# A change to a kernel

A Trainium2 kernel in raw Bass. Each change is traced through the code before it is run; then its result is given, and at the end why.

## The inputs

From the reference program:

~~~python
D_MODEL = 1024
BATCH = 1
SEQ = 512
DEPTH = 1
CHUNK = 64
N_META = 16
META_PAD = (CHUNK - N_META % CHUNK) % CHUNK
RMS_EPS = 1e-6
GLA_HEADS = 4
GLA_DK = D_MODEL // 8
GLA_DV = D_MODEL // 4
GLA_GATE_RANK = 16
GLA_GATE_NORM = 16.0
GLA_QK = GLA_HEADS * GLA_DK
GLA_VW = GLA_HEADS * GLA_DV
SSD_D_INNER = 2 * D_MODEL
SSD_HEADDIM = 64
SSD_HEADS = SSD_D_INNER // SSD_HEADDIM
SSD_GROUPS = 4
SSD_HPG = SSD_HEADS // SSD_GROUPS
SSD_STATE = 128
SSD_CONV = 4
SSD_BC = SSD_GROUPS * SSD_STATE
SSD_XBC = SSD_D_INNER + 2 * SSD_BC
PEER_HEADS = 8
PEER_N_KEYS = 128
PEER_N_EXPERTS = PEER_N_KEYS * PEER_N_KEYS
PEER_KEY_DIM = 256
PEER_HALF = PEER_KEY_DIM // 2
PEER_TOPK = 16
PEER_BLOCK = 256
IN_SPLITS = (GLA_QK, GLA_QK, GLA_VW, GLA_VW, GLA_GATE_RANK, SSD_D_INNER, SSD_XBC, SSD_HEADS, D_MODEL, D_MODEL)
IN_WIDTH = GLA_QK * 2 + GLA_VW * 2 + GLA_GATE_RANK + SSD_D_INNER + SSD_XBC + SSD_HEADS + 2 * D_MODEL
MIX_W = D_MODEL
HEAD_DIM = 64
ATTN_W = MIX_W // 2
def setup_inputs(seed=0):
    out = dict(first_inputs(seed))
    for name, value in second_inputs(seed + 1).items():
        if name != "x":
            out[name + "_2"] = value
    return out
def setup_inputs(seed=0):
    import zlib
    import numpy as np
    out = dict(_drawn_inputs(seed))
    spreads = {}
    factors = {'attn_sinks_2': 5.375,
     'mix_post_norm_2': 3.501,
     'ffn_pre_norm_2': 3.547,
     'conv_b_2': 6.953,
     'ffn_post_norm_2': 4.627}
    for name, (base, spread) in spreads.items():
        noise = np.random.default_rng([zlib.crc32(name.encode()), seed]).standard_normal(out[name].shape)
        drawn = base * np.exp(spread * noise) if base else spread * noise
        out[name] = __import__('jax').numpy.asarray(drawn.astype(out[name].dtype))
    for name, factor in factors.items():
        out[name] = (out[name] * factor).astype(out[name].dtype)
    return out
~~~

## The kernel

This version passes the check below. Parts that the changes do not touch are left out, as marked.

~~~python
from contextlib import ExitStack
import numpy as np
import concourse.bass as bass
from concourse import mybir
F32 = mybir.dt.float32
F32R = mybir.dt.float32r
U32 = mybir.dt.uint32
ALU = mybir.AluOpType
ACT = mybir.ActivationFunctionType
AX = mybir.AxisListType.X
P = 128
D = 1024
KD = D // P
SEQ = 512
META = 16
L = META + SEQ
NB = SEQ // P
CH = 64
EPS = 1e-6
RING = 4
# ... lines 21 to 23 left out
PEER_HEADS, KEYS, TOPK = 8, 128, 16
# ... lines 25 to 33 left out
    at, out = 0, {}
# ... lines 35 to 77 left out
        self.banks = ctx.enter_context(nc.psum_tensor("banks", [P, 8, 512], F32))
# ... lines 79 to 81 left out
    def sems(self, phase, names):
        self.in_use += [self.nc.alloc_semaphore(name=f"{phase}_{n}") for n in names.split()]
        return self.in_use[-len(names.split()):]
# ... lines 85 to 93 left out
    def const(self, name):
        if name in CONST2_AT:
            a, b = CONST2_AT[name]
            return self.consts2[:, a:b]
        a, b = CONST_AT[name]
        return self.consts[:, a:b]
# ... lines 100 to 114 left out
def norm_phase(k, name, src, dst, weight, groups, tiles, n, add=None):
# ... lines 116 to 119 left out
    with ExitStack() as ctx:
# ... lines 121 to 126 left out
        with nc.Block() as block:
# ... lines 128 to 156 left out
            def _(dve):
                nc.vector.memset(eps[:], EPS).then_inc(scaled, 1)
                done = 1
# ... lines 160 to 178 left out
def product3(nc, to, w, x, start, stop):
    nc.tensor.matmul(to, w[0], x[0], start=start, stop=False)
    nc.tensor.matmul(to, w[0], x[1], start=False, stop=False)
    return nc.tensor.matmul(to, w[1], x[0], start=False, stop=stop)
def split_phase(k, name, src, pair, tiles):
    nc = k.nc
    high_done, low_done = k.sems(name, "high_done low_done")
    high, low = pair
    with nc.Block() as block:
        @block.scalar
        def _(act):
            for t in range(tiles):
                nc.scalar.activation(high[:, t, :], src[:, t, :], ACT.Copy).then_inc(high_done, 1)
        @block.vector
        def _(dve):
# ... lines 194 to 200 stand in the diff
    U = RING
    assert mt % U == 0
    raws = RING if kt <= KD else 2
    per = 4 if halves == 1 else 2
    product, psum_read, gate_out, written, high_done, low_done = k.sems(
# ... lines 206 to 210 left out
    with ExitStack() as ctx:
        def sb(nm, shape, dt=F32):
            return ctx.enter_context(nc.sbuf_tensor(f"{name}_{nm}", shape, dt))
        raw = sb("raw", [P, raws, kt * P])
        high, low = sb("high", [P, 2, kt * P], F32R), sb("low", [P, 2, kt * P], F32R)
        temp = sb("t", [P, 2, n]) if gated else None
        temp2 = sb("t2", [P, n]) if finish == "gate_add" else None
# ... lines 218 to 223 stand in the diff
        def split_source(engine, op, tiles, done):
            if source is not None:
                for t in tiles:
                    engine.wait_ge(x_high, t + 1)
                    op(x[1][:, t, :], source[:, t, :], x[0][:, t, :].bitcast(F32), ALU.subtract).then_inc(done, 1)
        with nc.Block() as block:
# ... lines 230 to 233 left out
            def _(sp):
                with sp.Fori(0, mt // U) as g:
                    for r in range(U):
                        sp.wait_ge(low_done, g * U + (r + 1))
                        sp.dma_start(raw[:, r % raws, :],
                                     w_dram[bass.ds(g * U + r, 1), :, at:at + kt * P].rearrange("a p n -> (a p) n")
                                     ).then_inc(w_in[r % raws], 16)
# ... lines 241 to 246 stand in the diff
                with pe.Fori(0, mt // U) as g:
                    for r in range(U):
                        pe.wait_ge(low_done, g * U + (r + 1 + raws))
                        pe.wait_ge(psum_read, g * U + (r + 1))
                        for c in range(kt):
# ... lines 252 to 278 left out
            def _(dve):
# ... lines 280 to 285 left out
                def turn(g, first):
                    for r in range(U):
                        split(dve, g, r)
                        if r:
                            finish_tile(dve, g, r - 1)
                        elif not first:
                            finish_tile(dve, g - 1, U - 1)
# ... lines 293 to 298 left out
            def _(act):
# ... lines 300 to 306 left out
                for first, end, f in ((0, split_at, func), (split_at, mt // U, ACT.Silu)):
                    if first == end:
                        continue
                    with act.Fori(first, end) as g:
                        for r in range(U):
                            act.wait_ge(product, g * U + (r + 3))
                            if gated:
                                act.wait_ge(gate_out, g * U + (r + 1))
# ... lines 315 to 321 stand in the diff
    return slice(META + b * P, META + (b + 1) * P)
def small_products_phase(k, name, hn, w_low, low, w_dt, dt_raw):
    nc = k.nc
    done, evicted = k.sems(name, "done evicted")
# ... lines 326 to 352 left out
def gla_phase(k, name, hn, low, gate_w, wq, wk, wv, o):
# ... lines 354 to 360 left out
    with ExitStack() as ctx:
        def sb(n, shape):
            return ctx.enter_context(nc.sbuf_tensor(f"{name}_{n}", shape, F32))
        raw = sb("raw", [P, 4, KD * P])
        high, low_w = (ctx.enter_context(nc.sbuf_tensor(f"{name}_{n}", [P, 4, KD * P], F32R)) for n in ("high", "low"))
# ... lines 366 to 373 left out
        S = sb("S", [P, 8, GLA_DV])
        B = k.banks
        ident, tri = k.const("ident"), k.const("tri16")
# ... lines 377 to 379 left out
        def state_bank(c):
            if c == 0:
                return B[:, 1, 0:256]
            bank, at = 4 + 2 * ((c - 1) % 2) + (c - 1) // 4, ((c - 1) // 2 % 2) * 256
# ... lines 384 to 545 left out
    B = k.banks
    (biased, abs_done, u_done, v, neg, sums, diff, e_diff, exps) = k.sems(
        name, "biased abs_done u_done v neg sums diff e_diff exps")
# ... lines 549 to 551 left out
        def sb(nm):
            return ctx.enter_context(nc.sbuf_tensor(f"{name}_{nm}", [P, n], F32))
# ... lines 554 to 561 left out
                def step(ins):
                    ins.then_inc(v, 1)
                    done[0] += 1
                    dve.wait_ge(v, done[0])
# ... lines 566 to 619 left out
    B = k.banks
    T, H, HD = 6, SSD_HPG, SSD_HD
# ... lines 622 to 629 left out
        def sb(n, shape):
            return ctx.enter_context(nc.sbuf_tensor(f"{name}_{n}", shape, F32))
        raw_w = sb("raw_w", [P, 3, KD * P])
        high, low_w = (ctx.enter_context(nc.sbuf_tensor(f"{name}_{n}", [P, 2, KD * P], F32R)) for n in ("high", "low"))
        cw, dg = sb("cw", [P, T, 5]), sb("dg", [P, 4])
        xd, raw, acc = spare[:, 0:4, :], spare[:, 4:6, :], spare[:, 6:8, :]
# ... lines 636 to 639 left out
        S, decay = sb("S", [P, 4, H * HD]), sb("decay", [P, H * HD])
        yt = sb("yt", [P, 2, H * HD])
        ident = k.const("ident")
# ... lines 643 to 899 left out
                            split(g + 1, b - NB + 2)
                    add_skip(NB)
# ... lines 902 to 949 stand in the diff
                def store_part(half, part):
                    if part == 0:
                        sp.wait_ge(copied, (half + 1) * GROUPS)
                    r = slice(part * KEYS_PART, (part + 1) * KEYS_PART)
                    sp.dma_start(w_dram[r, :, half * HALF:(half + 1) * HALF].rearrange("i j n -> j i n"), out[:, r, :]
# ... lines 955 to 961 stand in the diff
                        if last + 4 <= t < last + 8:
                            for part in (2 * (t - last - 4), 2 * (t - last - 4) + 1):
                                store_part(half, part)
# ... lines 965 to 976 stand in the diff
                with sp.Fori(1, TILES // RING) as g:
                    for r in range(RING):
                        sp.wait_ge(a_full, g * RING + (r + 1 - RING))
                        others(g, r, 0)
                        sp.wait_ge(v_low, g * RING + (r + 1 - RING))
                        sp.dma_start(raw[:, r, :], v[bass.ds((g * RING + r) * P, P), :]).then_inc(raw_in[r], 16)
            @program.tensor
            def _(pe):
                def score(b):
# ... lines 986 to 992 stand in the diff
                    pe.wait_ge(hot_done, n + 1)
                    if n >= 2:
                        pe.wait_ge(copied, n - 1)
                    for i in range(PER):
                        last = nc.tensor.matmul(B[:, 2 + n % 2, i * P:(i + 1) * P], cols[:, n % 2, i, :], rws[:, n % 2, i, :],
                                                start=True, stop=True)
# ... lines 999 to 1008 stand in the diff
                score(0)
# ... lines 1010 to 1022 stand in the diff
                            spread(groups[c // 2])
# ... lines 1024 to 1035 stand in the diff
                for r in range(RING):
                    pe.wait_ge(v_low, r + 1)
                    pe.wait_ge(a_low, r + 1)
                    down(r, r == 0, False)
                with pe.Fori(1, TILES // RING - 1) as g:
                    for r in range(RING):
                        pe.wait_ge(v_low, g * RING + (r + 1))
                        pe.wait_ge(a_low, g * RING + (r + 1))
                        down(r, False, False)
                for t in range(TILES - RING, TILES):
# ... lines 1046 to 1056 stand in the diff
                    if t >= 2:
                        act.wait_ge(u_done, t - 1)
                    nc.scalar.activation(high[:, t % 2, :], raw[:, t % RING, :], ACT.Copy).then_inc(u_high, 1)
                def copy_out(n):
# ... lines 1061 to 1064 left out
                    i = (n % GROUPS) * PER
                    nc.scalar.activation(out[:, :, i:i + PER], B[:, 2 + n % 2, :].rearrange("p (t n) -> p n t", t=PER), ACT.Copy
                                         ).then_inc(copied, 1)
                def softmax_exp(b):
# ... lines 1069 to 1082 stand in the diff
                scores_copy(0)
# ... lines 1084 to 1093 stand in the diff
                    if t + 2 < TILES:
                        high_part(t + 2)
                    for n in groups[-1:]:
                        copy_out(n)
                    finish(t)
                    if 1 <= t + 1 < NB:
                        scores_copy(t + 1)
                def split(g, r, first):
                    act.wait_ge(raw_in[r], g * 16 + (16 * TILES // RING + 16))
                    if first and r < 2:
                        act.wait_ge(u_done, TILES - 1 + r)
                    else:
                        act.wait_ge(v_done, g * RING + (r - 1))
# ... lines 1107 to 1112 stand in the diff
                    for r in range(RING):
# ... lines 1114 to 1188 stand in the diff
                    if n >= 2:
                        dve.wait_ge(spread_done, n - 1)
                    four = slice(n * PER, (n + 1) * PER)
                    nc.vector.tensor_tensor(cols[:, n % 2], iota.unsqueeze(1).to_broadcast([P, PER, P]),
                                            chosen[:, 1, four].unsqueeze(2).to_broadcast([P, PER, P]), ALU.is_equal)
                    for i in range(PER):
                        at = slice(n * PER + i, n * PER + i + 1)
# ... lines 1196 to 1206 stand in the diff
                    if first and r < 2:
                        dve.wait_ge(a_stored[r], 16 * TILES // 2)
                    else:
                        dve.wait_ge(a_low, g * RING + (r - 1))
                        dve.wait_ge(a_high, g * RING + (r - 1))
                    nc.vector.tensor_tensor(A[:, r % 2, :], es[:, r, :], ws[:, r, :], ALU.mult).then_inc(a_full, 1)
                    dve.wait_ge(v_high, g * RING + (r + 1))
                    nc.vector.tensor_tensor(low[:, r % 2, :], raw[:, r, :], high[:, r % 2, :].bitcast(F32), ALU.subtract
                                            ).then_inc(v_low, 1)
# ... lines 1216 to 1227 stand in the diff
    nc = k.nc
    B = k.banks
    done, out, high_done, low_done = k.sems(name, "done out high_done low_done")
    w_in = k.sems(name, "w_in0 w_in1")
    W = 2 * P
    PARTS = w_dram.shape[2] // W
    with ExitStack() as ctx:
        raw = ctx.enter_context(nc.sbuf_tensor(f"{name}_raw", [P, 2, KD, W], F32))
        w = [ctx.enter_context(nc.sbuf_tensor(f"{name}_{n}", [P, 2, KD, W], F32R)) for n in ("high", "low")]
        with nc.Block() as block:
# ... lines 1238 to 1269 left out
            def _(act):
                act.wait_ge(done, 1)
                nc.scalar.activation(key[:], B[:, 0, :], ACT.Copy).then_inc(out, 1)
                for j in range(PARTS):
                    act.wait_ge(done, j + 2)
                    n, at = (P, 0) if j == 0 else (W, P + (j - 1) * W)
# ... lines 1276 to 1279 left out
def token_mixers_phase(k, name, q, key, value, sinks, out, rq, rkey, gate, rout):
    nc = k.nc
    B = k.banks
    SC, R_SC = A_HD ** -0.5, P ** -0.5
    (q_tile, scored, masked, max_done, exp_done, inv, normed, turned, turned_out, o_done, o_out, sunk) = k.sems(
        name, "q_tile scored masked max_done exp_done inv normed turned turned_out o_done o_out sunk")
# ... lines 1286 to 1292 left out
    with ExitStack() as ctx:
        def sb(n, shape):
            return ctx.enter_context(nc.sbuf_tensor(f"{name}_{n}", shape, F32))
# ... lines 1296 to 1301 left out
        S = sb("S", [P, NB, P])
        o, cent, sq, std, eps = sb("o", [P, SEQ]), sb("cent", [P, SEQ]), sb("sq", [P, SEQ]), sb("std", [P, SEQ]), sb("eps", [P, 1])
        band, ident = k.const("band"), k.const("ident")
# ... lines 1305 to 1333 left out
                    def turn(u):
                        kv, b = UNITS[u]
                        pe.wait_ge(normed, t * N + u + 1)
                        if u >= 2:
                            pe.wait_ge(turned_out, t * N + u - 1)
                        for j in range(width(b) // P):
                            last = nc.tensor.transpose(B[:, 2 + u % 2, block(j)], pr[:, u % 2, 1 + j * P:1 + (j + 1) * P], ident)
                        last.then_inc(turned, 1)
# ... lines 1342 to 1502 left out
def gated_conv_phase(k, name, x, source, w_dram, taps, y):
    nc = k.nc
    B = k.banks
    product, tap, gelu, y_full, y_high, y_done, high_done, low_done, x_high, x_low = k.sems(
        name, "product tap gelu y_full y_high y_done high_done low_done x_high x_low")
    w_in = k.sems(name, "w_in0 w_in1 w_in2 w_in3")
    with ExitStack() as ctx:
        def sb(n, shape, dt=F32):
            return ctx.enter_context(nc.sbuf_tensor(f"{name}_{n}", shape, dt))
        raw = sb("raw", [P, RING, KD * P])
        w = [sb(n, [P, 2, KD * P], F32R) for n in ("high", "low")]
        conv, ge = sb("conv", [P, RING, SEQ]), sb("ge", [P, 2, SEQ])
        with nc.Block() as block:
# ... lines 1516 to 1534 left out
            def _(dve):
# ... lines 1536 to 1541 left out
                with dve.Fori(0, 2 * FT // RING) as g:
                    for r in range(RING):
# ... lines 1544 to 1553 left out
                        if r % 2 == 1:
# ... lines 1555 to 1558 left out
                            high, low = (a[:, bass.ds(g * 2 + r // 2, 1), :].rearrange("p a n -> p (a n)") for a in y)
# ... lines 1560 to 1569 left out
            def _(act):
# ... lines 1571 to 1584 left out
                def turn(g, first):
                    for r in range(RING):
                        split(g, r)
                        if r < 2 and first:
                            continue
                        part = high_part if r % 2 else gelu_part
                        part(g, 0) if r >= 2 else part(g - 1, 1)
# ... lines 1592 to 1596 left out
def tiled(w, width=P):
    kk, m = w.shape
    return np.ascontiguousarray(w.reshape(kk // P, P, m // width, width).transpose(2, 1, 0, 3)).reshape(m // width, P, -1)
def rows(w):
# ... lines 1601 to 1603 left out
def layout(a):
# ... lines 1605 to 1610 left out
    q, kk, v, g_out, low, z, xbc, dt, ga, gb = np.split(w, cut[:-1], axis=1)
# ... lines 1612 to 1618 left out
    order = np.concatenate(group)
# ... lines 1620 to 1624 left out
    i["skip"] = column(np.repeat(a["ssd_d"][0], SSD_HD))
    i["ssd_norm"] = column(a["ssd_norm_w"][0])
    i["w_up_gla"], i["w_up_ssd"], i["w_out"] = tiled(a["w_up_gla"][0]), tiled(a["w_up_ssd"][0]), tiled(a["w_out"][0])
# ... lines 1628 to 1634 stand in the diff
                            for t in range(4)])
    i["w_qkg2"] = tiled(np.concatenate([qa[:, pairs], qr, kr, gr], 1))
    i["w_kv2"] = rows(np.concatenate([ka, va, vr], 1))
# ... lines 1638 to 1648 left out
def pair_of(nc, ctx, name, tiles, n):
    return [ctx.enter_context(nc.sbuf_tensor(f"{name}_{part}", [P, tiles, n], F32R)) for part in ("high", "low")]
def first_mixer(k, d, h):
    nc = k.nc
    with ExitStack() as ctx:
        def sb(n, shape):
            return ctx.enter_context(nc.sbuf_tensor(n, shape, F32))
# ... lines 1656 to 1658 left out
        gate_w, low = sb("gate_w", [GATE_RANK + 1, 512]), sb("low", [GATE_RANK + 1, L])
        with ExitStack() as scan:
            def sb2(n, shape):
                return scan.enter_context(nc.sbuf_tensor(n, shape, F32))
# ... lines 1663 to 1686 left out
            for half in range(2):
                product_phase(k, f"ups{half}", d["w_up_ssd"], y_pair, KD, KD, SEQ, "add" if half else "copy", dst=mixed_x,
                              at=half * D, source=y_x[:, half * KD:(half + 1) * KD, :])
# ... lines 1690 to 1700 left out
def first_experts(k, d, hx):
    nc = k.nc
    with ExitStack() as ctx:
        def sb(n, shape):
# ... lines 1705 to 1723 stand in the diff
    with ExitStack() as ctx:
        def sb(n, shape):
            return ctx.enter_context(nc.sbuf_tensor(n, shape, F32))
# ... lines 1727 to 1729 left out
        with ExitStack() as inner:
            def sb2(n, shape):
                return inner.enter_context(nc.sbuf_tensor(n, shape, F32))
# ... lines 1733 to 1776 left out
~~~

## The check

Each version is built for the chip and then run in the instruction-level simulator with its race detector on. The run must end, and the outputs must be finite and agree with the reference within bounds. A version can fail by a data race, a semaphore race, a deadlock, NaN or inf, wrong values, a read of memory that it has not written, or a refusal by the build. The simulator fills memory that was never written with NaN and refuses most reads of bytes that still belong to an earlier tile.

## Change 1, to the kernel above

~~~diff
--- before.py
+++ after.py
@@ -194,7 +194,8 @@
             for t in range(tiles):
                 dve.wait_ge(high_done, t + 1)
                 nc.vector.tensor_tensor(low[:, t, :], src[:, t, :], high[:, t, :].bitcast(F32), ALU.subtract).then_inc(low_done, 1)
-def product_phase(k, name, w_dram, x, kt, mt, n, finish, dst=None, other=None, at=0, source=None, silu_from=None):
+def product_phase(k, name, w_dram, x, kt, mt, n, finish, dst=None, other=None, at=0, source=None, silu_from=None,
+                  turn=None):
     nc = k.nc
     halves = 1 if n <= 512 else 2
     w = n // halves
@@ -218,6 +219,8 @@
         def psum(r):
             return k.banks[:, halves * (r % per):halves * (r % per) + halves, 0:w]
         def tile(a, m):
+            if len(a.shape) == 4:
+                return a[:, :, bass.ds(m, 1), :]
             return a[:, bass.ds(m, 1), :].rearrange("p a (h n) -> p (a h) n", h=halves)
         def flat(a, m):
             return a[:, bass.ds(m, 1), :].rearrange("p a n -> p (a n)")
@@ -241,6 +244,9 @@
             @block.tensor
             def _(pe):
                 pe.sem_inc(product, 2)
+                if turn is not None:
+                    for c in range(kt):
+                        nc.tensor.transpose(turn[:, c * P:(c + 1) * P], source[:, c, 0:P], k.const("ident"))
                 if source is not None:
                     pe.wait_ge(x_low, kt - len(range(1, kt, 3)))
                     pe.wait_ge(x_low_pool, len(range(1, kt, 3)))
@@ -315,7 +321,8 @@
                                 nc.scalar.activation(temp[:, r % 2, :].rearrange("p (h n) -> p h n", h=halves), psum(r), f
                                                      ).then_inc(psum_read, 1)
                             else:
-                                nc.scalar.activation(tile(dst, g * U + r), psum(r), f).then_inc(psum_read, 1)
+                                from_bank = psum(r) if len(dst.shape) == 3 else psum(r).rearrange("p h (b n) -> p b h n", n=P)
+                                nc.scalar.activation(tile(dst, g * U + r), from_bank, f).then_inc(psum_read, 1)
 def chunk_cols(c):
     return slice(0, META) if c == 0 else slice(META + (c - 1) * CH, META + c * CH)
 def block_cols(b):
@@ -902,48 +909,72 @@
 SCORE_STEPS = 5 * (2 * PEER_HEADS + PEER_HEADS) + 14
 HALF = 64
 PER = 4
-SPREAD_AT = [start + i for block in range(NB) for start in (12 + 26 * block, 22 + 26 * block) for i in range(HALF // (PER * 4))]
+DENSE = SEQ - P
+EXP_AT = (11, 27, 57, 87)
+SPREAD_AT = [start + i for start in (31, 40, 61, 70, 91, 100) for i in range(HALF // (PER * 4))]
+TAIL = SPREAD_AT[-1] + 1
+ROW_SLOTS = 5
+ROW_SLOTS_V = 4
+DOT_AT = ([18 + i for i in range(12)] + [31, 32, 33, 34] + [35, 36, 36, 37, 38, 38] + [40, 41, 42, 43] + [44 + i for i in range(16)]
+          + [61, 62, 63, 64] + [65, 66, 66, 67, 68, 68] + [70, 71, 72, 73] + [74 + i for i in range(16)]
+          + [91, 92, 93, 94] + [95, 96, 96, 97, 98, 98] + [100, 101, 102, 103])
+DOT_AT += [TAIL + (i * (KEYS - TAIL)) // (P - len(DOT_AT)) for i in range(P - len(DOT_AT))]
+def gathers_after(t):
+    first = 16
+    return [g for g in range(P) if t == (first if g < ROW_SLOTS else min(max(DOT_AT[g - ROW_SLOTS] + 2, first), KEYS - 1))]
 def spread_groups(t):
     if t not in SPREAD_AT:
         return []
     n = SPREAD_AT.index(t)
     return [4 * n + i for i in range(4)]
-def experts_phase(k, name, q, out, keys, hb, u, v, acc, early, w_dram, ws, es):
+def experts_phase(k, name, q, out, keys, hb, u, v, u_rows, by_token, gathered, acc, early, w_dram, ws, es):
     nc = k.nc
     B = k.banks
     H, SIDES = PEER_HEADS, 2 * PEER_HEADS
     LOW = -3.0e38
     TILES = KEYS
-    HALVES = 2 * NB
+    HALVES = DENSE // HALF
     GROUPS = HALF // PER
     STORES = 8
     KEYS_PART = KEYS // STORES
     (scored, scores_out, steps, passed, exp_need, exp_done, turned, chosen_out, hot_done, spread_done, copied,
-     u_high, u_low, u_done, gelu, v_high, v_low, v_done, a_full, a_high, a_low, added) = k.sems(
+     u_high, u_low, u_low_tail, u_done, gelu, v_high, v_low, v_done, a_full, a_high, a_low, added,
+     row_index, rows_ready, dotted, dot_gelu, row_weight, v_used, sparse_turned) = k.sems(
         name, "scored scores_out steps passed exp_need exp_done turned chosen_out hot_done spread_done copied "
-              "u_high u_low u_done gelu v_high v_low v_done a_full a_high a_low added")
+              "u_high u_low u_low_tail u_done gelu v_high v_low v_done a_full a_high a_low added "
+              "row_index rows_ready dotted dot_gelu row_weight v_used sparse_turned")
+    rows_in = k.sems(name, " ".join(f"rows_in{r}" for r in range(ROW_SLOTS)))
+    vrows_in = k.sems(name, " ".join(f"vrows_in{r}" for r in range(ROW_SLOTS_V)))
     raw_in, ws_in, es_in = (k.sems(name, " ".join(f"{n}_in{r}" for r in range(RING))) for n in ("raw", "ws", "es"))
     a_stored = k.sems(name, "a_stored0 a_stored1")
     (w_stored,) = k.sems(name, "w_stored")
     with ExitStack() as ctx:
         def sb(n, shape, dt=F32):
             return ctx.enter_context(nc.sbuf_tensor(f"{name}_{n}", shape, dt))
-        chosen = sb("chosen", [P, 3, SEQ])
+        chosen = sb("chosen", [P, 3, DENSE])
         top, idx, idxf = sb("top", [P, SIDES, TOPK]), sb("idx", [P, SIDES, TOPK], U32), sb("idxf", [P, SIDES, TOPK])
-        cand, crest = sb("cand", [P, H, TOPK * TOPK]), sb("crest", [P, H, TOPK * TOPK])
+        cand = sb("cand", [P, H, TOPK * TOPK])
         best, pos = sb("best", [P, H, TOPK]), sb("pos", [P, H, TOPK], U32)
         parts, partsf = sb("parts", [P, 2, H * TOPK], U32), sb("partsf", [P, 2, H * TOPK])
-        hot = crest[:].rearrange("p h (n a) -> p (h n) a", a=TOPK)
+        hot = cand[:].rearrange("p h (n a) -> p (h n) a", a=TOPK)
         picked, total = sb("picked", [P, 3, H * TOPK]), sb("total", [P, H])
         cols, rws = sb("cols", [P, 2, PER, P]), sb("rows", [P, 2, PER, P])
         raw = sb("raw", [P, RING, KD * P])
         high, low = sb("high", [P, 2, KD * P], F32R), sb("low", [P, 2, KD * P], F32R)
-        A = sb("A", [P, 2, SEQ])
-        ah, al = sb("ah", [P, 2, SEQ], F32R), sb("al", [P, 2, SEQ], F32R)
+        A = sb("A", [P, 2, DENSE])
+        ah, al = sb("ah", [P, 2, DENSE], F32R), sb("al", [P, 2, DENSE], F32R)
+        row_f, row_i, row_w = sb("row_f", [P, P]), sb("row_i", [P, P], U32), sb("row_w", [P, P])
+        dots = sb("dots", [P, P])
+        sparse = gathered[ROW_SLOTS - 1]
         weights = picked[:, 2, :].rearrange("p (h n) -> p h n", h=H)
         iota, iota16 = k.const("iota"), k.const("iota16")
-        def block_of(b):
-            return slice(b * P, (b + 1) * P)
+        def dense_of(b):
+            return slice((b - 1) * P, b * P)
+        def wait_u_low(engine, t):
+            if t < TAIL:
+                engine.wait_ge(u_low, t + 1)
+            else:
+                engine.wait_ge(u_low_tail, t - TAIL + 1)
         with nc.Block() as program:
             @program.sync
             def _(sp):
@@ -955,7 +986,7 @@
                                  ).then_inc(w_stored, 16)
                 for t in range(TILES):
                     if t >= RING:
-                        sp.wait_ge(u_low, t - RING + 1)
+                        wait_u_low(sp, t - RING)
                     sp.dma_start(raw[:, t % RING, :], u[t]).then_inc(raw_in[t % RING], 16)
                     for half in range(HALVES):
                         last = SPREAD_AT[(half + 1) * GROUPS // 4 - 1]
@@ -965,12 +996,12 @@
                 def others(g, r, base):
                     sp.dma_start(ws[:, r, :], w_dram[bass.ds(g * RING + r, 1)].rearrange("a p n -> (a p) n")).then_inc(ws_in[r], 16)
                     sp.dma_start(es[:, r, :], early[bass.ds(g * RING + r, 1)].rearrange("a p n -> (a p) n")).then_inc(es_in[r], 16)
-                sp.wait_ge(chosen_out, NB)
+                sp.wait_ge(chosen_out, NB - 1)
                 sp.wait_ge(w_stored, 16 * STORES * HALVES)
                 for r in range(RING):
                     sp.wait_ge(a_stored[r % 2], 16 * (r // 2 + 1))
                     others(0, r, 0)
-                    sp.wait_ge(u_low, TILES - RING + r + 1)
+                    wait_u_low(sp, TILES - RING + r)
                     sp.dma_start(raw[:, r, :], v[r * P:(r + 1) * P, :]).then_inc(raw_in[r], 16)
                 for s in a_stored:
                     sp.wait_ge(s, 16 * TILES // 2)
@@ -986,7 +1017,7 @@
                     if b:
                         pe.wait_ge(scores_out, b)
                     for r in range(SIDES):
-                        last = nc.tensor.matmul(B[:, 4 + r // 4, (r % 4) * KEYS:(r % 4 + 1) * KEYS], q[:, r, block_of(b)],
+                        last = nc.tensor.matmul(B[:, 2 + r // 4, (r % 4) * KEYS:(r % 4 + 1) * KEYS], q[:, b, r, :],
                                                 keys[:, r, :], start=True, stop=True)
                     last.then_inc(scored, 1)
                 def spread(n):
@@ -999,10 +1030,10 @@
                     last.then_inc(spread_done, 1)
                 def turn(b):
                     pe.wait_ge(steps, (b + 1) * SCORE_STEPS)
-                    if b == 0:
+                    if b == 1:
                         pe.wait_ge(scores_out, NB)
                     else:
-                        pe.wait_ge(chosen_out, b)
+                        pe.wait_ge(chosen_out, b - 1)
                     for j in range(3):
                         last = nc.tensor.transpose(B[:, 4, j * P:(j + 1) * P], picked[:, j, :], k.const("ident"))
                     last.then_inc(turned, 1)
@@ -1010,13 +1041,13 @@
                 for t in range(TILES):
                     groups = spread_groups(t)
                     if groups and groups[0] % (2 * GROUPS) == 0:
-                        turn(groups[0] // (2 * GROUPS))
-                    pe.wait_ge(u_low, t + 1)
+                        turn(groups[0] // (2 * GROUPS) + 1)
+                    wait_u_low(pe, t)
                     if t >= 2:
                         pe.wait_ge(gelu, t - 1)
                     for c in range(KD):
-                        last = product3(nc, B[:, t % 2, :], [a[:, t % 2, c * P:(c + 1) * P] for a in (high, low)],
-                                        [a[:, c, :] for a in hb], c == 0, c == KD - 1)
+                        last = product3(nc, B[:, t % 2, 0:DENSE], [a[:, t % 2, c * P:(c + 1) * P] for a in (high, low)],
+                                        [a[:, c, P:SEQ] for a in hb], c == 0, c == KD - 1)
                         if c == KD - 1:
                             last.then_inc(u_done, 1)
                         if groups and c % 2 == 1:
@@ -1024,12 +1055,13 @@
                     if 1 <= t + 1 < NB:
                         score(t + 1)
                 def down(t, first, end):
-                    order = range(2, KD + 2) if first else range(KD)
-                    for c in order:
-                        if first and c >= KD:
-                            pe.wait_ge(gelu, TILES - 1 + c - KD)
-                        m = c % KD
-                        last = product3(nc, B[:, m, :], [a[:, t % 2, m * P:(m + 1) * P] for a in (high, low)],
+                    order = (2, 3, 4, 5, 0, 1, 6, 7) if first else range(KD)
+                    for m in order:
+                        if first and m < 2:
+                            pe.wait_ge(gelu, TILES - 1 + m)
+                        if first and m == 6:
+                            pe.wait_ge(dotted, P)
+                        last = product3(nc, B[:, m, P:SEQ], [a[:, t % 2, m * P:(m + 1) * P] for a in (high, low)],
                                         [a[:, t % 2, :] for a in (ah, al)], first, end)
                     last.then_inc(v_done, 1)
                 pe.wait_ge(copied, HALVES * GROUPS)
@@ -1046,11 +1078,15 @@
                     pe.wait_ge(v_low, t + 1)
                     pe.wait_ge(a_low, t + 1)
                     down(t, False, t == TILES - 1)
+                pe.wait_ge(v_used, P)
+                for c in range(KD):
+                    last = nc.tensor.transpose(B[:, c, 0:P], sparse[:, c * P:(c + 1) * P], k.const("ident"))
+                last.then_inc(sparse_turned, 1)
             @program.scalar
             def _(act):
                 def scores_copy(b):
                     act.wait_ge(scored, b + 1)
-                    nc.scalar.activation(q[:, :, block_of(b)], B[:, 4:8, :].rearrange("p a (r n) -> p (a r) n", n=KEYS), ACT.Copy
+                    nc.scalar.activation(q[:, b], B[:, 2:6, :].rearrange("p a (r n) -> p (a r) n", n=KEYS), ACT.Copy
                                          ).then_inc(scores_out, 1)
                 def high_part(t):
                     act.wait_ge(raw_in[t % RING], 16 * (t // RING + 1))
@@ -1069,14 +1105,14 @@
                     act.wait_ge(exp_need, b + 1)
                     nc.scalar.activation(weights, weights, ACT.Exp).then_inc(exp_done, 1)
                 def choose(b):
-                    act.wait_ge(turned, b + 1)
-                    nc.scalar.activation(chosen[:, :, block_of(b)], B[:, 4, 0:3 * P].rearrange("p (a n) -> p a n", a=3), ACT.Copy
+                    act.wait_ge(turned, b)
+                    nc.scalar.activation(chosen[:, :, dense_of(b)], B[:, 4, 0:3 * P].rearrange("p (a n) -> p a n", a=3), ACT.Copy
                                          ).then_inc(chosen_out, 1)
                 def finish(t):
                     act.wait_ge(u_done, t + 1)
                     if t >= 2:
                         act.wait_ge(a_stored[t % 2], 16 * (t // 2))
-                    nc.scalar.activation(A[:, t % 2, :], B[:, t % 2, :], ACT.Gelu_apprx_tanh).then_inc(gelu, 1)
+                    nc.scalar.activation(A[:, t % 2, :], B[:, t % 2, 0:DENSE], ACT.Gelu_apprx_tanh).then_inc(gelu, 1)
                     act.wait_ge(gelu, t + 1)
                     act.dma_start(early[t], A[:, t % 2, :]).then_inc(a_stored[t % 2], 16)
                 high_part(0)
@@ -1084,10 +1120,13 @@
                 high_part(1)
                 for t in range(TILES):
                     groups = spread_groups(t)
-                    for b in range(NB):
-                        if t == SPREAD_AT[b * 2 * GROUPS // 4] - 2:
+                    if t == EXP_AT[0]:
+                        softmax_exp(0)
+                    for b in range(1, NB):
+                        start = SPREAD_AT[(b - 1) * 2 * GROUPS // 4]
+                        if t == EXP_AT[b]:
                             softmax_exp(b)
-                        if t == SPREAD_AT[b * 2 * GROUPS // 4]:
+                        if t == start:
                             choose(b)
                     for n in groups[:-1]:
                         copy_out(n)
@@ -1107,6 +1146,8 @@
                     nc.scalar.activation(high[:, r % 2, :], raw[:, r, :], ACT.Copy).then_inc(v_high, 1)
                     act.wait_ge(a_full, g * RING + (r + 1))
                     nc.scalar.activation(ah[:, r % 2, :], A[:, r % 2, :], ACT.Copy).then_inc(a_high, 1)
+                act.wait_ge(dotted, P)
+                nc.scalar.activation(dots[:], dots[:], ACT.Gelu_apprx_tanh).then_inc(dot_gelu, 1)
                 for r in range(RING):
                     split(0, r, True)
                 with act.Fori(1, TILES // RING) as g:
@@ -1114,75 +1155,108 @@
                         split(g, r, False)
             @program.gpsimd
             def _(pool):
+                def gather(g):
+                    if g >= ROW_SLOTS:
+                        pool.wait_ge(dotted, g - ROW_SLOTS + 1)
+                    nc.gpsimd.indirect_dma_start(gathered[g % ROW_SLOTS], None, u_rows,
+                                                 bass.IndirectOffsetOnAxis(ap=row_i[:, g:g + 1], axis=0)
+                                                 ).then_inc(rows_in[g % ROW_SLOTS], 16)
+                def gather_v(g):
+                    if g >= ROW_SLOTS_V:
+                        pool.wait_ge(v_used, g - ROW_SLOTS_V + 1)
+                    nc.gpsimd.indirect_dma_start(gathered[g % ROW_SLOTS_V], None, v,
+                                                 bass.IndirectOffsetOnAxis(ap=row_i[:, g:g + 1], axis=0)
+                                                 ).then_inc(vrows_in[g % ROW_SLOTS_V], 16)
                 for t in range(TILES):
-                    pool.wait_ge(u_high, t + 1)
-                    if t >= 2:
-                        pool.wait_ge(u_done, t - 1)
-                    nc.gpsimd.tensor_tensor(low[:, t % 2, :], raw[:, t % RING, :], high[:, t % 2, :].bitcast(F32), ALU.subtract
-                                            ).then_inc(u_low, 1)
+                    if t < TAIL:
+                        pool.wait_ge(u_high, t + 1)
+                        if t >= 2:
+                            pool.wait_ge(u_done, t - 1)
+                        nc.gpsimd.tensor_tensor(low[:, t % 2, :], raw[:, t % RING, :], high[:, t % 2, :].bitcast(F32),
+                                                ALU.subtract).then_inc(u_low, 1)
+                    for g in gathers_after(t):
+                        if g == 0:
+                            pool.wait_ge(row_index, 1)
+                        gather(g)
+                pool.wait_ge(dotted, P)
+                for g in range(P):
+                    gather_v(g)
             @program.vector
             def _(dve):
                 done = [0]
                 def step(ins):
                     ins.then_inc(steps, 1)
                     done[0] += 1
-                def settle():
+                dots_done = [0]
+                def dot():
+                    g = dots_done[0]
+                    dots_done[0] += 1
+                    dve.wait_ge(rows_in[g % ROW_SLOTS], 16 * (g // ROW_SLOTS + 1))
+                    nc.vector.tensor_tensor_reduce(gathered[g % ROW_SLOTS], gathered[g % ROW_SLOTS], by_token, 1.0, 0.0,
+                                                   ALU.mult, ALU.add, dots[:, g:g + 1]).then_inc(dotted, 1)
+                settled = [0]
+                def settle(dots_to=None):
+                    settled[0] += 1
+                    if dots_to is not None and dots_done[0] < dots_to and settled[0] % 3 != 1:
+                        dot()
                     dve.wait_ge(steps, done[0])
                     dve.sem_inc(passed, 1)
-                def sixteen(rows, values, spare_values, top_of, index_of):
+                def sixteen(rows, values, top_of, index_of, dots_to):
                     for r in range(rows):
                         step(nc.vector.max(top_of(r)[:, 0:8], values(r)))
-                    settle()
+                    settle(dots_to)
                     for r in range(rows):
                         step(nc.vector.max_index(index_of(r)[:, 0:8], top_of(r)[:, 0:8], values(r)))
-                    if spare_values is values:
-                        settle()
+                    settle(dots_to)
                     for r in range(rows):
-                        step(nc.vector.match_replace(spare_values(r), top_of(r)[:, 0:8], values(r), LOW))
-                    settle()
+                        step(nc.vector.match_replace(values(r), top_of(r)[:, 0:8], values(r), LOW))
+                    settle(dots_to)
                     for r in range(rows):
-                        step(nc.vector.max(top_of(r)[:, 8:16], spare_values(r)))
-                    settle()
+                        step(nc.vector.max(top_of(r)[:, 8:16], values(r)))
+                    settle(dots_to)
                     for r in range(rows):
-                        step(nc.vector.max_index(index_of(r)[:, 8:16], top_of(r)[:, 8:16], spare_values(r)))
-                    settle()
-                def route(b):
+                        step(nc.vector.max_index(index_of(r)[:, 8:16], top_of(r)[:, 8:16], values(r)))
+                    settle(dots_to)
+                def route(b, dots_to=None):
+                    settled[0] = 0
                     def score_rows(r):
-                        return q[:, r, block_of(b)]
+                        return q[:, b, r, :]
                     dve.wait_ge(scores_out, b + 1)
                     dve.sem_inc(passed, 1)
-                    sixteen(SIDES, score_rows, score_rows, lambda r: top[:, r, :], lambda r: idx[:, r, :])
+                    sixteen(SIDES, score_rows, lambda r: top[:, r, :], lambda r: idx[:, r, :], dots_to)
                     step(nc.vector.tensor_copy(idxf[:], idx[:]))
                     square = [P, H, TOPK, TOPK]
                     step(nc.vector.tensor_tensor(cand[:].rearrange("p h (a c) -> p h a c", a=TOPK),
                                                  top[:, 0::2, :].unsqueeze(3).to_broadcast(square),
                                                  top[:, 1::2, :].unsqueeze(2).to_broadcast(square), ALU.add))
-                    settle()
-                    sixteen(H, lambda r: cand[:, r, :], lambda r: crest[:, r, :], lambda r: best[:, r, :], lambda r: pos[:, r, :])
-                    if b:
-                        dve.wait_ge(chosen_out, b)
+                    settle(dots_to)
+                    sixteen(H, lambda r: cand[:, r, :], lambda r: best[:, r, :], lambda r: pos[:, r, :], dots_to)
+                    if b > 1:
+                        dve.wait_ge(chosen_out, b - 1)
                     nc.vector.tensor_tensor(weights, best[:], best[:, :, 0:1].to_broadcast([P, H, TOPK]), ALU.subtract
                                             ).then_inc(exp_need, 1)
                     pos_f = pos[:].rearrange("p h n -> p (h n)")
                     step(nc.vector.tensor_scalar(parts[:, 0, :], pos_f, 4, None, ALU.logical_shift_right))
                     step(nc.vector.tensor_scalar(parts[:, 1, :], pos_f, 15, None, ALU.bitwise_and))
-                    settle()
+                    settle(dots_to)
                     step(nc.vector.tensor_copy(partsf[:], parts[:]))
-                    settle()
+                    settle(dots_to)
                     for side in range(2):
                         step(nc.vector.tensor_tensor(hot, partsf[:, side, :].unsqueeze(2).to_broadcast([P, P, TOPK]),
                                                      iota16.unsqueeze(1).to_broadcast([P, P, TOPK]), ALU.is_equal))
-                        settle()
+                        settle(dots_to)
                         h4 = hot.rearrange("p (h n) a -> p h n a", h=H)
                         step(nc.vector.tensor_tensor(h4, h4, idxf[:, side::2, :].unsqueeze(2).to_broadcast(square), ALU.mult))
-                        settle()
+                        settle(dots_to)
                         step(nc.vector.tensor_reduce(picked[:, side, :], hot, AX, ALU.add))
-                        settle()
+                        settle(dots_to)
+                    while dots_to is not None and dots_done[0] < dots_to:
+                        dot()
                     dve.wait_ge(exp_done, b + 1)
                     step(nc.vector.tensor_reduce(total[:], weights, AX, ALU.add))
-                    settle()
+                    settle(dots_to)
                     step(nc.vector.reciprocal(total[:], total[:]))
-                    settle()
+                    settle(dots_to)
                     step(nc.vector.tensor_tensor(weights, weights, total[:].unsqueeze(2).to_broadcast([P, H, TOPK]), ALU.mult))
                     assert done[0] == SCORE_STEPS * (b + 1), done
                 def one_hots(n):
@@ -1196,11 +1270,32 @@
                         last = nc.vector.tensor_scalar(rws[:, n % 2, i, :], iota, chosen[:, 0, at], chosen[:, 2, at],
                                                        ALU.is_equal, ALU.mult)
                     last.then_inc(hot_done, 1)
-                for b in range(NB):
-                    route(b)
-                    dve.wait_ge(chosen_out, b + 1)
-                    for n in range(b * 2 * GROUPS, (b + 1) * 2 * GROUPS):
+                route(0)
+                settle()
+                step(nc.vector.scalar_tensor_tensor(row_f[:], picked[:, 0, :], float(KEYS), picked[:, 1, :], ALU.mult, ALU.add))
+                step(nc.vector.tensor_copy(row_w[:], picked[:, 2, :]))
+                settle()
+                nc.vector.tensor_copy(row_i[:], row_f[:]).then_inc(row_index, 1)
+                done[0] -= 2
+                for b in range(1, NB):
+                    start = SPREAD_AT[(b - 1) * 2 * GROUPS // 4]
+                    route(b, sum(at < start for at in DOT_AT))
+                    dve.wait_ge(chosen_out, b)
+                    for n in range((b - 1) * 2 * GROUPS, b * 2 * GROUPS):
+                        at = SPREAD_AT[n // 4]
+                        while n % 4 == 0 and DOT_AT[dots_done[0]] < at:
+                            dot()
                         one_hots(n)
+                for t in range(TAIL, TILES):
+                    dve.wait_ge(u_high, t + 1)
+                    dve.wait_ge(u_done, t - 1)
+                    nc.vector.tensor_tensor(low[:, t % 2, :], raw[:, t % RING, :], high[:, t % 2, :].bitcast(F32), ALU.subtract
+                                            ).then_inc(u_low_tail, 1)
+                    while dots_done[0] < P and DOT_AT[dots_done[0]] <= t:
+                        dot()
+                assert dots_done[0] == P
+                dve.wait_ge(dot_gelu, 1)
+                nc.vector.tensor_tensor(dots[:], dots[:], row_w[:], ALU.mult).then_inc(row_weight, 1)
                 def full_and_lows(g, r, first):
                     dve.wait_ge(ws_in[r], g * 16 + 16)
                     dve.wait_ge(es_in[r], g * 16 + 16)
@@ -1216,12 +1311,24 @@
                     dve.wait_ge(a_high, g * RING + (r + 1))
                     nc.vector.tensor_tensor(al[:, r % 2, :], A[:, r % 2, :], ah[:, r % 2, :].bitcast(F32), ALU.subtract
                                             ).then_inc(a_low, 1)
+                def add_row(g, r, first):
+                    dve.wait_ge(vrows_in[r], g * 16 + 16)
+                    if first:
+                        dve.wait_ge(row_weight, 1)
+                        nc.vector.tensor_scalar(sparse, gathered[r], dots[:, 0:1], None, ALU.mult).then_inc(v_used, 1)
+                        return
+                    dve.wait_ge(v_used, g * RING + r)
+                    nc.vector.scalar_tensor_tensor(sparse, gathered[r], dots[:, bass.ds(g * RING + r, 1)], sparse, ALU.mult, ALU.add
+                                                   ).then_inc(v_used, 1)
                 for r in range(RING):
                     full_and_lows(0, r, True)
+                    add_row(0, r, r == 0)
                 with dve.Fori(1, TILES // RING) as g:
                     for r in range(RING):
                         full_and_lows(g, r, False)
+                        add_row(g, r, False)
                 dve.wait_ge(v_done, TILES)
+                dve.wait_ge(sparse_turned, 1)
                 for c in range(KD):
                     nc.vector.tensor_tensor(acc[:, c, :], acc[:, c, :], B[:, c, :], ALU.add).then_inc(added, 1)
 def keys_values_phase(k, name, x, w_dram, key, value):
@@ -1628,7 +1735,7 @@
     i["ln_ffn"], i["ln_final"] = column(a["ln_ffn_w"][0]), column(a["ln_final_w"])
     i["w_q"] = tiled(a["peer_w_q"][0])
     i["keys"] = np.ascontiguousarray(a["peer_sub_keys"][0].reshape(2 * PEER_HEADS, KEYS, P).transpose(2, 0, 1))
-    i["u"], i["v"] = tiled(a["peer_u"][0].T), a["peer_v"][0]
+    i["u"], i["v"], i["u_rows"] = tiled(a["peer_u"][0].T), a["peer_v"][0], a["peer_u"][0]
     w2 = a["w_in_2"][0]
     qa, ka, va, qr, kr, vr, gr = np.split(w2, np.cumsum([512, 128, 128, 512, 512, 512]), axis=1)
     pairs = np.concatenate([np.concatenate([np.arange(t * 64, t * 64 + 64), np.arange((t + 4) * 64, (t + 4) * 64 + 64)])
@@ -1705,19 +1812,23 @@
             return ctx.enter_context(nc.sbuf_tensor(n, shape, F32))
         hb = pair_of(nc, ctx, "hb", KD, SEQ)
         ln_ffn, ln_final = sb("ln_ffn", [P, KD]), sb("ln_final", [P, KD])
-        early = nc.dram_tensor("early_experts", (KEYS, P, SEQ), F32, kind="Internal").ap()
-        w_dram = nc.dram_tensor("expert_weights", (KEYS, KEYS, SEQ), F32, kind="Internal").ap()
+        early = nc.dram_tensor("early_experts", (KEYS, P, DENSE), F32, kind="Internal").ap()
+        w_dram = nc.dram_tensor("expert_weights", (KEYS, KEYS, DENSE), F32, kind="Internal").ap()
         shared = sb("shared", [P, 2 * PEER_HEADS * SEQ + KEYS * HALF])
-        q_end = 2 * PEER_HEADS * SEQ
-        q = shared[:, 0:q_end].rearrange("p (r n) -> p r n", n=SEQ)
+        q_end, q_block = 2 * PEER_HEADS * SEQ, 2 * PEER_HEADS * P
+        normed = shared[:, 0:KD * SEQ].rearrange("p (c n) -> p c n", n=SEQ)
+        q = shared[:, 0:q_end].rearrange("p (b r n) -> p b r n", b=NB, n=P)
         out = shared[:, q_end:q_end + KEYS * HALF].rearrange("p (i n) -> p i n", n=HALF)
         keys = shared[:, q_end:q_end + 2 * PEER_HEADS * KEYS].rearrange("p (r n) -> p r n", n=KEYS)
-        ws = shared[:, 0:RING * SEQ].rearrange("p (r n) -> p r n", n=SEQ)
-        es = shared[:, RING * SEQ:2 * RING * SEQ].rearrange("p (r n) -> p r n", n=SEQ)
+        ws = shared[:, q_block:q_block + RING * DENSE].rearrange("p (r n) -> p r n", n=DENSE)
+        es = shared[:, q_block + RING * DENSE:q_block + 2 * RING * DENSE].rearrange("p (r n) -> p r n", n=DENSE)
+        rows_ring = sb("rows_ring", [P, 3, D])
+        gathered = [rows_ring[:, j, :] for j in range(3)] + [shared[:, j * D:(j + 1) * D] for j in range(2)]
+        by_token = k.banks[:, 6:8, :].rearrange("p a n -> p (a n)")
         load_phase(k, "load2", [(ln_ffn[:], d["ln_ffn"]), (ln_final[:], d["ln_final"]), (keys, d["keys"])])
-        norm_phase(k, "ln2", hx, q, ln_ffn, 1, KD, SEQ)
-        product_phase(k, "pq", d["w_q"], hb, KD, 2 * PEER_HEADS, SEQ, "copy", dst=q, source=q)
-        experts_phase(k, "experts", q, out, keys, hb, d["u"], d["v"], hx, early, w_dram, ws, es)
+        norm_phase(k, "ln2", hx, normed, ln_ffn, 1, KD, SEQ)
+        product_phase(k, "pq", d["w_q"], hb, KD, 2 * PEER_HEADS, SEQ, "copy", dst=q, source=normed, turn=by_token)
+        experts_phase(k, "experts", q, out, keys, hb, d["u"], d["v"], d["u_rows"], by_token, gathered, hx, early, w_dram, ws, es)
         norm_phase(k, "ln3", hx, hx, ln_final, 1, KD, SEQ)
 def second_block(k, d, x2):
     nc = k.nc
~~~

### Trace

1. Hunks in order.
- `product_phase` gains `turn`: transposes of `source[:, c, 0:P]` into `turn`, placed before the `x_low` waits. `tile` and the eviction accept a 4-D `dst`.
- Constants: DENSE = 384, EXP_AT, SPREAD_AT (24 starts), TAIL = 104, ROW_SLOTS 5, ROW_SLOTS_V 4, DOT_AT, `gathers_after`.
- `experts_phase`: new semaphores; `crest` removed and `hot` aliases `cand`; new row_f, row_i, row_w, dots; `sparse = gathered[4]`.
- SP: `wait_u_low`. PE: score banks 2 to 5, `turn(b)` for b = 1..3, `down` order, final transposes. ACT: exp, choose, gelu over dots. Pool: gathers, subtractions below TAIL. DVE: dots, route, tail subtractions, `add_row`.
- `first_experts`: q block-major, normed, ws/es moved, `rows_ring`, `gathered`, `by_token` = banks 6 and 7.

2. Constants. SPREAD_AT = 31..34, 40..43, 61..64, 70..73, 91..94, 100..103. HALF//(PER*4) = 4, so six starts give 24 entries, 96 groups; HALVES = 6, GROUPS = 16, 96 agrees. TAIL = 104. DOT_AT: 12+4+6+4+16 = 42, +4+6+4+16 = 72, +4+6+4 = 86. Then 42 entries 104 + i*24//42, ending at 104+23 = 127. Total 128.

3. Does `turn` collide with product banks? In `product_phase`, n = 512, halves 1, per 4: banks 0 to 3. `turn` uses banks 6 and 7, untouched by `psum(r)`. Source is F32, identity F32, output F32. Output chunks of 128 columns, c = 4 begins bank 7; none crosses a bank. Each transpose with 128 tokens gives tokens on partitions. `normed` was written by the previous phase, closed by its Block. Does a transpose later lose to a matmul's flag? Other banks only. It closes.

4. Does pq write `q` over `normed` while it is read? normed covers shared[0:4096]; q is shared[0:8192] in block-major order. Tile m writes all four blocks at b*2048 + m*128. Block 0 and 1 lie in normed. The source is read by the PE transposes and by the subtractions. The first eviction waits `product >= 3`, i.e. one finished PE tile; PE waited x_low for all subtractions, and its transposes precede the matmuls on PE in order, and matmuls complete in program order. So the product increment of tile 0 follows the transposes. The high parts read hx-derived or normed? `x[0]` is read by the subtraction after `x_high`. It closes as far as printed.

5. Eviction shapes: `tile(dst, m)` is `[P, 4, 1, 128]`; `psum(r)` is `[P, 1, 512]`, rearranged "p h (b n) -> p b h n" = `[P,4,1,128]`. Equal. Is `len(dst.shape) == 3` safe when dst is None? The branch is the ungated else, already using `tile(dst, ...)`. For other callers dst is 3-D. `flat(a, m)` with `other` is 3-D.

6. Scores. `score(b)` uses banks 2 + r//4 = 2..5, while by_token occupies 6 and 7 throughout the u loop. u products use banks 0 and 1, spread banks 2 and 3, turn bank 4. score(1..3) comes at t = 0..2, and spread starts at t = 31, with `turn(1)` waiting `scores_out >= NB`. Spread at t = 31 follows turn on PE. Banks 2 and 3 then free. It closes.
 scores_copy(b) writes q[:, b] where score(b) read its stationary operands; waits scored. Fine.

7. When does `gathered[3]`, `gathered[4]` = shared[0:2048], which is exactly q[:, 0], become free? Route(0) reads q[:, 0] as scores and replaces in place. Gathers run after `row_index`, which follows `settle()` after all route(0) steps. DVE instructions before it are waited through `steps`. Pool waits `row_index` 1. Score 0 on PE finished earlier. It closes. ws begins at q_block = 2048: ws 2048..3584, es 3584..5120, all q blocks 1 and 2. SP waits `chosen_out >= 3`, after route(3). `keys` in `out` and stores as before.

8. `steps` arithmetic: route(0) reaches SCORE_STEPS. Let the count be checked: with in-place replacement, settles change but steps do not: 5*24 + steps idxf, cand, parts 2, partsf, 3*2 hot, total, recip, weights = 2+2+1+6+3 = 14. Agreed. Then two extra steps push to SCORE_STEPS+2, and `done[0] -= 2` without lowering the semaphore. So for route(1) the semaphore runs two ahead of `done`. `settle` then waits `steps >= done[0]`, satisfied with the last two step instructions unfinished. Question: is `steps` truly bumped by both extras?

9. `step(...)` calls `ins.then_inc(steps, 1)`, so yes: row_f and row_w each increment. After route(0): `steps` = S = 134. row_f, row_w: 136, `settle` waits 136. `done[0]` back to 134. In route(1), the first max: done 135, semaphore 137 on completion. After 16 maxes, done = 150; the semaphore reaches 150 when 14 of 16 finished. max_index of row 14 and 15 read `top` rows 14, 15 whose writes are not covered by the wait. The max_index on row 0 also precedes. The Trainium skill states that the DRAIN does not make a same-engine read-after-write safe and that AWS's compiler treats it as needing a semaphore. So the detector sees maxes 14 and 15 unordered with their max_index, unless something else orders them.

10. Does another wait cover? `passed` is incremented by `dve.sem_inc(passed, 1)`; no printed line waits on it. The `dot()` calls inside settle wait `rows_in`, not the DVE. Later, single-step settles: idxf and cand steps, settle waits two short, so `sixteen(H...)` reads cand with neither completion awaited: fully exposed, back to back. `step(total reduce); settle; reciprocal` in route(1) likewise: reciprocal reads total unwaited. Do semaphore decrements exist? None printed: `done[0] -= 2` is Python only.

11. Could `sem_inc(passed)` act as an engine drain? The Trainium skill's PSUM page says a sequencer instruction waits only for dispatch of earlier ones. So no completion order comes from it. The assert `done[0] == SCORE_STEPS*(b+1)` holds, so the build does not stop there: that is why the subtraction is written.

12. PE `turn(b)` waits `steps >= (b+1)*SCORE_STEPS`: for b = 1, 268. The semaphore hits 268 two steps before the weights multiply finishes (270 at end). So PE may transpose `picked[:, 2]` while the reciprocal or the multiply has yet to run: the read of weights races with the DVE write, across engines, and would also give unnormalised weights in value. This is a race as well as possibly wrong values.

13. Remaining places, briefly. `settle()` after route(0) waits 134 properly. Gather slots: gather g waits dotted g−4, sem per slot, so single in flight per slot. V gathers wait dotted P, slots 0 to 3; `sparse` is slot 4, free after all dots. v_used g − 3. `dot` writes its product over `gathered` in place, with by_token in PSUM: one PSUM input, legal. `down` waits dotted P before m = 6, where by_token lies. u_low_tail order is single-engine. Nothing there precedes step 9 in time; route(1) begins early.

14. Weighing: the certain event is the step count running two ahead of `done`, so every settle in routes 1 to 3 is short by two, and the first unordered pair is max rows 14 and 15 of route(1) against their max_index. With detection on, that is reported first, as a data race; wrong weights in step 12 would come later. The forecast is a data race.

Verdict before the run: it fails with a data race (chance of passing: 6 in 100).

### Result

The version failed with a data race.

~~~text
RaceCondition: Single-core race (core 0)
READ(experts_top) without proper synchronization with prior op WRITE(experts_top) which is DVE instruction #951, but this READ is only synchronized with DVE instructions through #950.
Prior Instruction I-13260 : DVE Max out=[dt.float32@experts_top_set+224:[[256, 128], [1, 8]]] in=[dt.float32@shared_set+3840:[[16384, 128], [1, 128]]]  update:S[experts_steps]++1
Current Instruction I-13278 : DVE MaxIndex out=[dt.uint32@experts_idx_set+224:[[256, 128], [1, 8]]] in=[dt.float32@experts_top_set+224:[[256, 128], [1, 8]], dt.float32@shared_set+3840:[[16384, 128], [1, 128]]]  update:S[experts_steps]++1
~~~

## Trying a fix

Steps 8 and 9 found it: `done[0] -= 2` leaves `steps` two ahead. Write #951, `Max` at `experts_top` offset 224, is row 14 of `route(1)`; its `MaxIndex` is covered only through #950. Counting the two extras on `row_index` also mends step 12's `turn` wait.

~~~diff
--- before.py
+++ after.py
@@ -1177,5 +1177,5 @@
                     for g in gathers_after(t):
                         if g == 0:
-                            pool.wait_ge(row_index, 1)
+                            pool.wait_ge(row_index, 3)
                         gather(g)
                 pool.wait_ge(dotted, P)
@@ -1273,9 +1273,9 @@
                 route(0)
                 settle()
-                step(nc.vector.scalar_tensor_tensor(row_f[:], picked[:, 0, :], float(KEYS), picked[:, 1, :], ALU.mult, ALU.add))
-                step(nc.vector.tensor_copy(row_w[:], picked[:, 2, :]))
-                settle()
+                nc.vector.scalar_tensor_tensor(row_f[:], picked[:, 0, :], float(KEYS), picked[:, 1, :], ALU.mult, ALU.add
+                                               ).then_inc(row_index, 1)
+                nc.vector.tensor_copy(row_w[:], picked[:, 2, :]).then_inc(row_index, 1)
+                dve.wait_ge(row_index, 2)
                 nc.vector.tensor_copy(row_i[:], row_f[:]).then_inc(row_index, 1)
-                done[0] -= 2
                 for b in range(1, NB):
                     start = SPREAD_AT[(b - 1) * 2 * GROUPS // 4]
~~~

With only route steps on `steps`, 134 per block, each `settle` again covers every issued step, and `turn(1)` waits for all 268. `row_index` reaches 2 before `row_i` reads `row_f` and 3 before Pool gathers. The new count is small and its last increment follows the DVE wait. The larger risk is a fault in the dots, tail or V gathers, none of which the failed run finished; their printed waits appear to close. Chance of passing: 77 in 100.

The patched version passed the check.

The run confirms that the patched program ends with no race and with outputs within the check's bounds in the simulator; it was not run on a chip. The patch cures the fault: `steps` and the build-time count agree again, and the two added writes are awaited on `row_index`. It gives up no part of the change. The dots, the tail and the V gathers ran to the end; neither hunk was tested alone.

## Why change 1 failed

A same-engine read of bytes that an earlier DVE instruction wrote needs a semaphore wait or an explicit drain that puts it after that write; the Trainium skill's VectorE page says that the DRAIN alone does not make such a read safe and that AWS's compiler treats it as needing a semaphore. Before the change every `step` raised `steps` and `done[0]` together, so each `settle` waited for exactly the steps that had been issued, and the assert on the count spoke for the semaphore too.

On a chip, fifteen DVE operations separate the named pair, and the Trainium skill measured that one intervening operation removes the staleness. The same shortfall leaves `reciprocal` reading `total` straight after its reduce, which that page's stale-read measurements make likely to be stale, and lets PE transpose `picked` early. Harm is therefore likely; not run.

The trace in hindsight. Steps 8 and 9 decided it and hold. Steps 10 and 12 extend the shortfall to `cand`, `total` and PE's `turn`. Step 10's "back to back" is false for `cand`: the sixth `settle` of route(1) issues a `dot()` between the add that writes `cand` and `sixteen(H...)`, though neither that `dot()` nor the short wait orders the read after the write. The failing run stopped before those pairs, but the code supports them: in route(1) of the failing version 268 is met when the `total` reduce ends. In the patched version only the weights multiply brings `steps` to 268. Step 4 rested partly on left-out lines of the product phase. The passing run bears out steps 3 to 7 and 13 in the simulator only.

To carry over. When instructions are added through a helper that both increments a semaphore and keeps a build-time count, check that any correction of the count also matches the semaphore's value. An assert on the count alone cannot show that later waits are short.
